# A change to a kernel

A Trainium2 kernel in raw Bass. Each change is traced through the code before it is run; then its result is given, and at the end why.

## The inputs

From the reference program:

~~~python
D_MODEL = 1024
BATCH = 1
SEQ = 512
DEPTH = 2
DEC_BATCH = 8
DEC_SEQ = 8
PAST_LEN = 4096
PAGE_SIZE = 128
N_A_LAYERS = DEPTH // 2
N_B_LAYERS = DEPTH - N_A_LAYERS
D_RNN = D_MODEL
RG_BLOCKS = 8
RG_BLOCK_W = D_RNN // RG_BLOCKS
CONV_W = 4
RG_C = 8.0
HEAD_DIM = 64
N_HEADS = D_MODEL // HEAD_DIM
N_KV_HEADS = 4
GROUP = N_HEADS // N_KV_HEADS
WINDOW = 128
ROPE_THETA = 10000.0
N_KEYS = 128
N_EXPERTS = N_KEYS * N_KEYS
PEER_HEADS = 8
PEER_TOPK = 16
D_KEY = 256
PEER_CHUNK = 128
EPS = 1e-6
kernel_name = 'yoco_rglru_swa_sink_peer_step'
_drawn_inputs = setup_inputs
def setup_inputs(seed: int = 0) -> dict:
    key = jax.random.key(seed)
    ks = jax.random.split(key, 32)
    f32 = jnp.float32
    def nrm(k, shape, scale):
        return jax.random.normal(k, shape, f32) * scale
    def gain(k, shape):
        return 1.0 + 0.02 * jax.random.normal(k, shape, f32)
    na, nb = N_A_LAYERS, N_B_LAYERS
    a0 = jax.random.uniform(ks[10], (na, D_RNN), f32, 0.9, 0.999)
    return {
        'x_prompt': nrm(ks[0], (BATCH, SEQ, D_MODEL), 1.0),
        'x_sample': nrm(ks[1], (DEC_BATCH, DEC_SEQ, D_MODEL), 1.0),
        'state_conv': nrm(ks[2], (na, DEC_BATCH, CONV_W - 1, D_RNN), 1.0),
        'state_h': nrm(ks[3], (na, DEC_BATCH, D_RNN), 0.5),
        'cache_k': nrm(ks[4], (DEC_BATCH, WINDOW, N_KV_HEADS, HEAD_DIM), 1.0),
        'cache_v': nrm(ks[5], (DEC_BATCH, WINDOW, N_KV_HEADS, HEAD_DIM), 1.0),
        'rg_norm': gain(ks[6], (na, D_MODEL)),
        'rg_w_in': nrm(ks[7], (na, D_MODEL, 2 * D_RNN), D_MODEL ** -0.5),
        'rg_conv_w': nrm(ks[8], (na, CONV_W, D_RNN), CONV_W ** -0.5),
        'rg_conv_b': nrm(ks[9], (na, D_RNN), 0.02),
        'rg_wa': nrm(ks[11], (na, RG_BLOCKS, RG_BLOCK_W, RG_BLOCK_W), RG_BLOCK_W ** -0.5),
        'rg_ba': nrm(ks[12], (na, D_RNN), 0.02),
        'rg_wx': nrm(ks[13], (na, RG_BLOCKS, RG_BLOCK_W, RG_BLOCK_W), RG_BLOCK_W ** -0.5),
        'rg_bx': nrm(ks[14], (na, D_RNN), 0.02),
        'rg_lambda': jnp.log(a0) - jnp.log1p(-a0),
        'rg_w_out': nrm(ks[15], (na, D_RNN, D_MODEL), D_RNN ** -0.5),
        'kv_norm': gain(ks[16], (D_MODEL,)),
        'w_kv': nrm(ks[17], (D_MODEL, 2 * N_KV_HEADS * HEAD_DIM), D_MODEL ** -0.5),
        'attn_norm': gain(ks[18], (nb, D_MODEL)),
        'w_q': nrm(ks[19], (nb, D_MODEL, N_HEADS * HEAD_DIM), D_MODEL ** -0.5),
        'sinks': nrm(ks[20], (nb, N_HEADS), 1.0),
        'w_o': nrm(ks[21], (nb, N_HEADS * HEAD_DIM, D_MODEL), (N_HEADS * HEAD_DIM) ** -0.5),
        'ffn_norm': gain(ks[22], (DEPTH, D_MODEL)),
        'peer_wq': nrm(ks[23], (DEPTH, D_MODEL, PEER_HEADS * D_KEY), D_MODEL ** -0.5),
        'peer_subkeys': nrm(ks[24], (DEPTH, 2, N_KEYS, D_KEY // 2), (D_KEY // 2) ** -0.5),
        'peer_u': nrm(ks[25], (DEPTH, N_EXPERTS, D_MODEL), D_MODEL ** -0.5),
        'peer_v': nrm(ks[26], (DEPTH, N_EXPERTS, D_MODEL), 0.1),
        'final_norm': gain(ks[27], (D_MODEL,)),
    }
def setup_inputs(seed=0):
    import zlib
    import numpy as np
    out = dict(_drawn_inputs(seed))
    spreads = {}
    factors = {'rg_ba': 8.0,
     'rg_bx': 7.859,
     'kv_norm': 2.856,
     'attn_norm': 8.0,
     'sinks': 12.006,
     'ffn_norm': 5.47,
     'final_norm': 9.624}
    for name, (base, spread) in spreads.items():
        noise = np.random.default_rng([zlib.crc32(name.encode()), seed]).standard_normal(out[name].shape)
        drawn = base * np.exp(spread * noise) if base else spread * noise
        out[name] = __import__('jax').numpy.asarray(drawn.astype(out[name].dtype))
    for name, factor in factors.items():
        out[name] = (out[name] * factor).astype(out[name].dtype)
    return out
~~~

## The kernel

This version passes the check below. Parts that the changes do not touch are left out, as marked.

~~~python
from contextlib import ExitStack
import concourse.bass as bass
from concourse import mybir
F32 = mybir.dt.float32
F32R = mybir.dt.float32r
U32 = mybir.dt.uint32
ALU = mybir.AluOpType
ACT = mybir.ActivationFunctionType
X = mybir.AxisListType.X
P = 128
D = 1024
NC = D // P
TP, NB, TS = 512, 8, 8
T = TP + NB * TS
# ... lines 15 to 18 left out
GRP = NH // NKV
WIN = 128
NQB = TP // WIN
PH, TOPK = 8, 16
KEYS = 128
DN = 384
ND = DN // P
GB = 32
NGB = DN // GB
NA = KEYS * DN // TP
SMP = NB * TS
S0 = SMP
S1 = P
ROWS = 8
GATH = 2 * (S0 + S1)
EPS = 1e-6
BIG = -3.0e38
C_ID, C_IOTA, C_FOLD = 0, P, 2 * P
C_COS = C_FOLD + SMP
C_SIN = C_COS + T
C_MP = C_SIN + T
# ... lines 40 to 48 left out
P_SINK = P_H0 + NC * NB
P_SKS = P_SINK + NH
P_SK = P_SKS + 1
P_N = P_SK + 4 * KEYS
# ... lines 53 to 57 left out
    if w in (W_A, W_X):
        return D_A + NC * (w - W_A + 1)
    return w + 1 + 2 * (NC - 1)
# ... lines 61 to 94 stand in the diff
def after(name, l, n):
    return PER_LAYER[name] * l + n
class Chain:
    def __init__(self, eng, sem):
        self.eng, self.sem, self.n = eng, sem, 0
    def did(self, ins):
        ins.then_inc(self.sem, 1)
        self.n += 1
    def settle(self):
        self.eng.wait_ge(self.sem, self.n)
class Span:
    def __init__(self, nc, at, end):
        self.nc, self.at, self.end = nc, at, end
    def take(self, name, shape, dt=F32):
        size = 4
        for n in shape[1:]:
            size *= n
        t = self.nc.alloc_sbuf_tensor_at(name, shape, dt, offset=self.at, align_bytes=32)
        self.at += -(-size // 32) * 32
        assert self.at <= self.end, (name, self.at, self.end)
        return t
SB_LO, SB_HI = 16512, 229344
def decoder(nc, xin, consts, params, wts, wv, stconv, kcT, kc, vc, uT, u, v,
            yT, convP, hOut, kNew, vNewP, vNewS, kKeep, vKeep, convS, gate_dram, s_dram):
    with ExitStack() as ctx:
        sems = {}
        def sem(name):
            if name not in sems:
                sems[name] = ctx.enter_context(nc.semaphore(name))
            return sems[name]
        ps = ctx.enter_context(nc.psum_tensor("ps", [P, 8, 512], F32))
# ... lines 126 to 128 left out
        prm = base.take("prm", [P, P_N])
# ... lines 130 to 142 left out
        ident = cst[:, C_ID:C_ID + P]
        iota = cst[:, C_IOTA:C_IOTA + P]
        fold = cst[:, C_FOLD:C_FOLD + SMP]
        st = Span(nc, x_at, xn_at)
        ig = st.take("ig", [P, NC, T])
        dec = st.take("dec", [P, NC, T])
        st = Span(nc, free_at, SB_HI)
# ... lines 150 to 157 left out
        st = Span(nc, x_at, xn_at)
# ... lines 159 to 161 left out
        st = Span(nc, free_at, SB_HI)
# ... lines 163 to 172 left out
        st = Span(nc, rot_at, wv_at)
        pss = st.take("pss", [P, NB, WIN + TS])
        pssT = st.take("pssT", [P, NB, P])
        st = Span(nc, wv_at, SB_HI)
# ... lines 177 to 180 left out
        st = Span(nc, free_at, SB_HI)
        rowsB = st.take("rowsB", [P, ROWS // 2, D])
        phid = st.take("phid", [P, S0 + S1])
        pick = st.take("pick", [P, S0 + S1], U32)
        pgate = st.take("pgate", [P, S0 + S1])
        sring = st.take("sring", [P, 4, 2, DN])
        slotT = st.take("slotT", [P, 3, DN])
        slot = st.take("slot", [P, 2, 3, P])
        exs = st.take("exs", [P, 2, PH])
        top_at = st.at
        sv = st.take("sv", [P, 4, 2 * PH, TOPK])
        si = st.take("si", [P, 4, 2 * PH, TOPK], U32)
        svS = st.take("svS", [P, PH, TOPK])
        siS = st.take("siS", [P, PH, TOPK], U32)
        cv = st.take("cv", [P, PH, TOPK])
        ci = st.take("ci", [P, PH, TOPK], U32)
        cab = st.take("cab", [P, 2, PH, TOPK], U32)
        cabf = st.take("cabf", [P, 2, PH, TOPK])
        cand = st.take("cand", [P, PH, TOPK * TOPK])
        cand2 = st.take("cand2", [P, PH, TOPK * TOPK])
        gblk_at = st.at
        gblk = st.take("gblk", [P, 2, KEYS, GB])
        st = Span(nc, top_at, gblk_at)
        hotA = st.take("hotA", [P, HOTS, KEYS])
# ... lines 205 to 214 stand in the diff
        more_at = st.at
        raw2 = st.take("raw2", [P, 4, NC, P])
        low2 = Span(nc, more_at, SB_HI).take("low2", [P, 4, NC, P], F32R)
        rowsA = Span(nc, xn_at, free_at).take("rowsA", [P, ROWS // 2, D])
        st = Span(nc, x_at, xn_at)
        ytok = st.take("ytok", [P, ND, D])
# ... lines 221 to 229 left out
        def halves(lo):
            return ps[:, lo:lo + 2, 0:H2]
        def two(ap):
            return ap.rearrange("p (h t) -> p h t", h=2)
        def sbank(u):
            return ps[:, 4 * (u % 2):4 * (u % 2) + 2, :]
        def dbank(d):
            return 2 * (d % 2)
        def wide(b):
            return ps[:, b:b + 2, :].rearrange("p b n -> p (b n)")
# ... lines 240 to 246 stand in the diff
        block = ctx.enter_context(nc.Block())
        @block.sync
        def _(spq):
            for h in range(2):
                spq.dma_start(xT[:, 4 * h:4 * h + 4], xin[:, 4 * h:4 * h + 4]).then_inc(sem(f"x_loaded{h}"), 16)
            spq.dma_start(prm[:, :], params).then_inc(sem("params_loaded"), 16)
            def load_weights(lo, hi):
                for w in range(lo, hi):
                    if w - 2 in (W_A, W_X):
                        spq.wait_ge(sem("tile_done"), tiles_made(w - 2))
                    elif w >= 2:
                        spq.wait_ge(sem("w_split"), splits_made(w - 2))
                    spq.dma_start(raw[:, w % 2], wts[w]).then_inc(sem(f"w_loaded{w % 2}"), 16)
            def experts(l):
                w_end, d_end = (W_K, W_N)[l], (D_K, D_N)[l]
                def load_gates(g):
                    spq.dma_start(gt[:, g % 2], gate_dram[l].rearrange("b p (g n) -> p b g n", n=GE * GB)[:, :, g]
# ... lines 264 to 307 left out
            spq.wait_ge(sem("d_free"), D_A)
            spq.dma_start(convP, xpre[:, :, TP:TP + CW - 1]).then_inc(sem("states_out"), 16)
# ... lines 310 to 323 left out
            spq.dma_start(kNew, kR[:, :, TP - WIN:T]).then_inc(sem("out_done"), 16)
# ... lines 325 to 337 left out
        def _(pool):
# ... lines 339 to 342 left out
            def split_weights(lo, hi):
                for w in range(lo, hi):
# ... lines 345 to 357 left out
                    if W_PQ0 <= w < W_K or w >= W_PQ1:
                        pool.wait_ge(sem("qh_ready"), w + 1 - (W_PQ0 if w < W_K else W_PQ1 - 2 * PH))
# ... lines 360 to 365 left out
                    pool.wait_ge(sem("wh_ready"), n + 1 - (2 * PH if w >= W_K else 0))
# ... lines 367 to 376 left out
                    pool.wait_ge(sem("row_used"), after("row_used", l, k - ROWS + 1))
# ... lines 378 to 399 left out
        def _(act):
# ... lines 401 to 413 left out
            def high_weight(l, f):
# ... lines 415 to 417 left out
                act.activation(high[:, w % 2], raw[:, w % 2], ACT.Copy).then_inc(sem("qh_ready"), 1)
            def split_x(k):
                for c in range(NC):
                    act.wait_ge(sem("x_whole"), k * NC + c + 1)
                    act.activation(xh[:, c], xn[:, c], ACT.Copy).then_inc(sem("xh_ready"), 1)
            def rg_lru():
# ... lines 424 to 429 left out
                for f in range(NC):
                    act.wait_ge(sem("tile_done"), D_IN + f + 1)
                    act.activation(two(gate[:, f]), halves(dbank(f)), ACT.Gelu_apprx_tanh
                                   ).then_inc(sem("d_free"), 1)
                act.wait_ge(sem("pad_ready"), 1)
                act.wait_ge(sem("st_loaded"), 16)
                for f in range(NC):
# ... lines 437 to 439 left out
                    act.activation(xpre[:, f, CW - 1:CW - 1 + H2], ps[:, b, 0:H2], ACT.Copy)
                    act.activation(xpre[:, f, CW - 1 + H2:CW - 1 + TP], ps[:, b + 1, 0:TP - H2], ACT.Copy
                                   ).then_inc(sem("pre_copied"), 1)
                    act.activation(xpreS[:, f, :, CW - 1:],
                                   ps[:, b + 1, TP - H2:H2].rearrange("p (b s) -> p b s", b=NB),
                                   ACT.Copy).then_inc(sem("d_free"), 1)
                for k, (d0, dst, bias) in enumerate(((D_A, rg, P_BA), (D_X, ig, P_BX))):
                    for f in range(NC):
                        act.wait_ge(sem("tile_done"), d0 + f + 1)
                        act.activation(two(dst[:, f]), halves(dbank(d0 + f)), ACT.Sigmoid,
                                       bias=prm[:, bias + f:bias + f + 1]).then_inc(sem("d_free"), 1)
                act.wait_ge(sem("d_free"), D_OUT)
# ... lines 452 to 462 left out
                split_x(X_OUT)
            def queries(l):
# ... lines 465 to 473 stand in the diff
                    if f + 2 < 2 * PH:
# ... lines 475 to 483 stand in the diff
                copy_scores(2 * PH - 1)
            def high_tile(l, m):
                if m < KEYS:
                    act.wait_ge(sem(f"t_loaded{m % 4}"), 16 * (l * KEYS // 4 + m // 4 + 1))
                else:
                    act.wait_ge(sem(f"v_loaded{m % 8}"), 16 * (l * KEYS // 8 + (m - KEYS) // 8 + 1))
                if m >= 3:
                    act.wait_ge(sem("mm_done"), after("mm_done", l, m - 2))
                elif m:
                    act.wait_ge(sem("tile_done"), (D_K, D_N)[l] - 2 + m)
                act.activation(high[:, (m + 2) % 3], tile_raw(m), ACT.Copy).then_inc(sem("hi_ready"), 1)
            def hidden(l):
# ... lines 496 to 499 left out
                def copy_slots(t):
                    act.wait_ge(sem("turned"), after("turned", l, t + 1))
                    act.activation(slotT[:, :, t * P:(t + 1) * P],
                                   ps[:, TURN, 0:3 * P].rearrange("p (a t) -> p a t", a=3),
                                   ACT.Copy).then_inc(sem("slot_ready"), 1)
                def weigh_ones(g):
                    act.wait_ge(sem("ones_made"), after("ones_made", l, g + 1))
                    for i in range(4):
                        n, k = 4 * g + i, (4 * g + i) % HOTS
                        ins = act.activation(hotB[:, k], hotB[:, k], ACT.Copy, scale=slotT[:, 2, n:n + 1])
                    ins.then_inc(sem("hot"), 1)
                def copy_gates(g):
                    b = g * 4 // GB
                    if g * 4 % GB == 0 and b >= 2:
                        act.wait_ge(sem(f"g_stored{b % 2}"), after("g_stored", l, 16 * (b // 2)))
                    act.wait_ge(sem("g_done"), after("g_done", l, g + 1))
                    act.activation(gblk[:, b % 2, :, g * 4 % GB:g * 4 % GB + 4],
                                   ps[:, 2 + g % 2, :].rearrange("p (t k) -> p k t", t=4),
                                   ACT.Copy).then_inc(sem("g_copied"), 1)
                def store_gates(b):
                    act.wait_ge(sem("g_copied"), after("g_copied", l, (b + 1) * GB // 4))
# ... lines 521 to 523 left out
                for m in range(KEYS):
                    p = m // 2
                    act.wait_ge(sem("mm_done"), after("mm_done", l, m + 1))
                    if m % 2 == 0 and p >= 4:
# ... lines 528 to 556 stand in the diff
                    if n >= 3:
                        act.wait_ge(sem("mm_done"), after("mm_done", l, KEYS + n - 2))
                    act.activation(hh[:, n % 3], sring[:, n // 2 % 4, n % 2], ACT.Copy
# ... lines 560 to 562 left out
                for n in range(KEYS):
                    if n + 2 < KEYS:
                        high_hidden(n + 2)
                    if n + 3 < KEYS:
                        high_tile(l, KEYS + n + 3)
                    if n == PHID1_AT:
                        act.wait_ge(sem("row_used"), after("row_used", l, S0 + S1))
                        act.activation(phid[:, S0:], phid[:, S0:], ACT.Gelu).then_inc(sem("phid_ready"), 1)
                act.wait_ge(sem("mm_done"), after("mm_done", l, 2 * KEYS))
                for c in (0, 2):
                    act.activation(ytok[:, c], wide(YC[c]), ACT.Copy).then_inc(sem("y_copied"), 1)
# ... lines 574 to 584 left out
            def attention():
# ... lines 586 to 603 left out
                for u in range(NQB * NKV):
# ... lines 605 to 607 left out
                    act.activation(prT[:, u % 2].rearrange("p (b j) k -> p b (j k)", b=2), ps[:, 2:4, :],
                                   ACT.Copy).then_inc(sem("prT_ready"), 1)
# ... lines 610 to 616 left out
                act.activation(pssN[:, :, :].rearrange("p (b j) k -> p b (j k)", b=2), ps[0:TS, 6:8, :],
                               ACT.Copy).then_inc(sem("pssT_ready"), 1)
# ... lines 619 to 632 left out
        def _(dve):
# ... lines 634 to 659 left out
            def add_residual(d0):
                for f in range(NC):
                    dve.wait_ge(sem("tile_done"), d0 + f + 1)
                    dve.tensor_tensor(two(xT[:, f]), two(xT[:, f]), halves(dbank(d0 + f)), ALU.add
                                      ).then_inc(sem("d_free"), 1)
            def rg_lru():
# ... lines 666 to 684 left out
                for f in range(NC):
                    dve.wait_ge(sem("pre_copied"), f + 1)
                    dve.wait_ge(sem("d_free"), D_IN + NC + f + 1)
# ... lines 688 to 703 left out
                for f in range(NC):
                    dve.wait_ge(sem("d_free"), D_X + f + 1)
# ... lines 706 to 735 left out
                chain.did(dve.tensor_copy(hlast[:, :, 0:1], rg[:, :, TP - 1:TP]))
                dve.tensor_copy(hlast[:, :, 1:1 + NB],
                                rg[:, :, TP:T].rearrange("p c (b s) -> p c b s", b=NB)[:, :, :, TS - 1]
                                ).then_inc(sem("hlast_ready"), 1)
                add_residual(D_OUT)
                dve.wait_ge(sem("d_free"), D_PQ0)
# ... lines 742 to 748 stand in the diff
                chain.settle()
                for t in range(4):
                    chain.did(dve.max_index(si[:, t, j, 0:8], sv[:, t, j, 0:8], b[:, t]))
                    chain.did(dve.match_replace(sc2[:, t], sv[:, t, j, 0:8], b[:, t], BIG))
                chain.settle()
                for t in range(4):
                    ins = dve.max(sv[:, t, j, 8:16], sc2[:, t])
                    if t < 3:
                        chain.did(ins)
                ins.then_inc(sem("sc_read"), 1)
                chain.settle()
# ... lines 760 to 782 stand in the diff
                    nonlocal rows_done
                    for k in range(rows_done, min(rows_done + n, GATH)):
                        c = k % (S0 + S1)
                        row = row_slot(k)
                        if k == S0 + S1:
                            dve.wait_ge(sem("phid_ready"), after("phid_ready", l, 1))
                            chain.did(dve.tensor_tensor(phid[:, 0:S0], phid[:, 0:S0], pgate[:, 0:S0], ALU.mult))
                            chain.settle()
                        if k == S0 + S1 + S0:
                            dve.wait_ge(sem("phid_ready"), after("phid_ready", l, 2))
                            chain.did(dve.tensor_tensor(phid[:, S0:], phid[:, S0:], pgate[:, S0:], ALU.mult))
                            dve.wait_ge(sem("row_used"), after("row_used", l, k))
                            chain.did(dve.tensor_copy(accS0[:, :], wide(ACC)))
                            chain.settle()
                        dve.wait_ge(sem(f"row_loaded{k % ROWS}"), 16 * (GATH // ROWS * l + k // ROWS + 1))
                        if k < S0 + S1:
                            if k == 0:
                                dve.wait_ge(sem("xs_done"), after("xs_done", l, 1))
                            dve.scalar_tensor_tensor(row, row, 1.0, wide(XS0 if k < S0 else XS1), ALU.mult, ALU.mult,
                                                     accum_out=phid[:, c:c + 1]).then_inc(sem("row_used"), 1)
                        elif c in (0, S0):
                            dve.tensor_scalar(wide(ACC), row, phid[:, c:c + 1], None, ALU.mult
                                              ).then_inc(sem("row_used"), 1)
                        else:
                            dve.wait_ge(sem("row_used"), after("row_used", l, k))
                            dve.scalar_tensor_tensor(wide(ACC), row, phid[:, c:c + 1], wide(ACC), ALU.mult, ALU.add
                                                     ).then_inc(sem("row_used"), 1)
                    rows_done = min(rows_done + n, GATH)
                def by_head(ap):
                    return ap.rearrange("p (h k) -> p h k", k=TOPK)
                def best_pairs(svt, sit, nh, g, ex, ia, ib, free=None, between=None):
                    c, c2 = cand[:, 0:nh], cand2[:, 0:nh]
                    s4 = svt.rearrange("p (h a) k -> p h a k", a=2)
                    sif, sb = keyP[:, 0:2 * nh * TOPK], by_head(sbP[:, 0:nh * TOPK])
                    chain.did(dve.tensor_copy(sb, s4[:, :, 1]))
                    chain.did(dve.tensor_copy(by_head(sif), sit))
                    chain.settle()
                    chain.did(dve.tensor_tensor(
                        c.rearrange("p h (i j) -> p h i j", i=TOPK),
                        s4[:, :, 0].unsqueeze(3).broadcast_to([P, nh, TOPK, TOPK]),
                        sb.unsqueeze(2).broadcast_to([P, nh, TOPK, TOPK]), ALU.add))
                    chain.settle()
                    for h in range(nh):
                        chain.did(dve.max(cv[:, h, 0:8], c[:, h]))
                        if g and h % 4 == 3:
                            dots(1)
                    chain.settle()
                    for h in range(nh):
                        chain.did(dve.max_index(ci[:, h, 0:8], cv[:, h, 0:8], c[:, h]))
                        chain.did(dve.match_replace(c2[:, h], cv[:, h, 0:8], c[:, h], BIG))
                        if g and h % 2:
                            dots(1)
                    chain.settle()
                    for h in range(nh):
                        chain.did(dve.max(cv[:, h, 8:16], c2[:, h]))
                        if g and h % 4 == 3:
                            dots(1)
# ... lines 840 to 842 left out
                    if free:
                        dve.wait_ge(sem(free[0]), free[1])
                    dve.tensor_tensor(ex, cv[:, 0:nh], cv[:, 0:nh, 0:1].broadcast_to([P, nh, TOPK]),
# ... lines 846 to 852 stand in the diff
                    chain.did(dve.tensor_scalar(cab[:, 1, 0:nh], ci[:, 0:nh], TOPK - 1, None, ALU.bitwise_and))
                    chain.settle()
                    for a in range(2):
                        chain.did(dve.tensor_copy(cabf[:, a, 0:nh], cab[:, a, 0:nh]))
                    chain.settle()
                    f4 = sif.rearrange("p (h a k) -> p h a k", a=2, k=TOPK)
                    eq = [b_.rearrange("p h (k i) -> p h k i", k=TOPK) for b_ in (c, c2)]
                    for a in range(2):
                        chain.did(dve.tensor_tensor(
                            eq[a], cabf[:, a, 0:nh].unsqueeze(3).broadcast_to([P, nh, TOPK, TOPK]),
                            iotaP[:, 0:TOPK].unsqueeze(1).unsqueeze(1).broadcast_to([P, nh, TOPK, TOPK]),
                            ALU.is_equal))
                        dots(g)
                    chain.settle()
                    for a in range(2):
                        chain.did(dve.tensor_tensor(
                            eq[a], eq[a], f4[:, :, a].unsqueeze(2).broadcast_to([P, nh, TOPK, TOPK]),
                            ALU.mult))
                        dots(g)
                    chain.settle()
                    for a in range(2):
# ... lines 874 to 880 stand in the diff
                def normalise(n, nh, ex):
                    dve.wait_ge(sem("ex_out"), after("ex_out", l, n))
                    chain.did(dve.tensor_reduce(exs[:, 0, 0:nh], ex, X, ALU.add))
# ... lines 884 to 886 left out
                    return dve.tensor_tensor(ex, ex, exs[:, 1, 0:nh].unsqueeze(2).broadcast_to([P, nh, TOPK]),
                                             ALU.mult)
                def normalise_sparse():
                    chain.did(normalise(2, PH // 2, by_head(pgate[:, 0:S0])))
                    chain.did(normalise(2, PH, by_head(pgate[:, S0:])))
                def normalise_dense(t):
# ... lines 893 to 898 stand in the diff
                    dve.wait_ge(sem("slot_ready"), after("slot_ready", l, t + 1))
                    for g in range(t * P // 4, (t + 1) * P // 4):
                        if g >= HOTS // 4:
                            dve.wait_ge(sem("g_done"), after("g_done", l, g + 1 - HOTS // 4))
                        k = 4 * g % HOTS
                        for a, hot in enumerate((hotA, hotB)):
                            ins = dve.tensor_tensor(
# ... lines 906 to 912 stand in the diff
                    dve.wait_ge(sem(f"s_loaded{n // 2 % 4}"), 16 * (l * KEYS // 8 + n // 8 + 1))
                    dve.wait_ge(sem(f"gt_loaded{n // GE % 2}"), after("gt_loaded", l, 16 * (n // GE // 2 + 1)))
                    hb = sring[:, n // 2 % 4, n % 2].rearrange("p (b t) -> p b t", b=NGB)
                    dve.tensor_tensor(hb, hb, gt[:, n // GE % 2, :, n % GE * GB:(n % GE + 1) * GB], ALU.mult
# ... lines 917 to 922 left out
                    dve.wait_ge(sem("consts_loaded"), 16)
                def low_tile(m):
# ... lines 925 to 946 stand in the diff
                for n in range(3):
                    gate_hidden(n)
# ... lines 949 to 951 left out
                dots(DOTS_UP - rows_done)
                for n in range(KEYS):
                    if n + 3 < KEYS:
                        gate_hidden(n + 3)
                    dots(1)
# ... lines 957 to 959 left out
                    dots(n % 2)
                dots(GATH)
                dve.wait_ge(sem("mm_done"), after("mm_done", l, 2 * KEYS))
                dve.tensor_copy(ytok[:, 1], wide(YC[1])).then_inc(sem("y_copied"), 1)
                dve.wait_ge(sem("row_used"), after("row_used", l, GATH))
                dve.tensor_copy(accS1[:, :], wide(ACC)).then_inc(sem("a_copied"), 1)
                for k in range(NC):
                    dve.wait_ge(sem("y_turned"), after("y_turned", l, k + 1))
                    dve.tensor_tensor(xT[:, k, 0:TP], xT[:, k, 0:TP], ps[:, (2, 3, 0, 1)[k % 4], :], ALU.add
                                      ).then_inc(sem("y_added"), 1)
                dve.wait_ge(sem("fold_done"), l + 1)
                dve.tensor_tensor(xT[:, :, TP:T], xT[:, :, TP:T], ps[:, ACC, :].rearrange("p (c t) -> p c t", c=NC),
# ... lines 972 to 974 left out
            def rope(d0, n, dst):
                for f in range(n):
# ... lines 977 to 980 left out
                    dve.tensor_tensor(two(rc[:, r]), halves(dbank(d)), two(atc[:, 0:T]), ALU.mult
                                      ).then_inc(sem("d_free"), 1)
                    chain.settle()
                    dve.wait_ge(sem("d_free"), d + 1)
# ... lines 985 to 987 left out
            def attention():
# ... lines 989 to 1004 left out
                def scale_max(u):
                    n, kv = divmod(u, NKV)
                    p, m = pr[:, u % 2], sm[:, u % 2]
                    lo = 0 if n else WIN
# ... lines 1009 to 1021 left out
                    sk = prm[:, P_SINK + kv * GRP:P_SINK + (kv + 1) * GRP]
# ... lines 1023 to 1102 left out
                dve.wait_ge(sem("d_free"), D_PQ1)
# ... lines 1104 to 1114 left out
        def _(pe):
# ... lines 1116 to 1124 left out
            def project_tile(w0, d0, f, k):
                i, w, d = f % 2, w0 + f, d0 + f
                pe.wait_ge(sem("w_split"), splits_made(w))
                if d >= 2:
                    pe.wait_ge(sem("d_free"), d - 1)
# ... lines 1130 to 1137 left out
            def project(w0, d0, n, k):
                for f in range(n):
                    project_tile(w0, d0, f, k)
            def rg_gates():
                for w, d0 in ((W_A, D_A), (W_X, D_X)):
                    pe.wait_ge(sem(f"w_loaded{w % 2}"), 16 * (w // 2 + 1))
                    for f in range(NC):
                        d = d0 + f
                        pe.wait_ge(sem("xc_ready"), f + 1)
                        pe.wait_ge(sem("d_free"), d - 1)
                        for h in range(2):
                            ins = pe.matmul(ps[:, dbank(d) + h, 0:H2], raw[:, w % 2, f],
                                            xc[:, f, h * H2:(h + 1) * H2], start=True, stop=True)
                        ins.then_inc(sem("tile_done"), 1)
            def experts(l):
                w0, d0 = (W_PQ0, W_PQ1)[l], (D_PQ0, D_PQ1)[l]
                def scores(j):
                    pe.wait_ge(sem("d_free"), d0 + j + 1)
                    if j >= 2:
# ... lines 1157 to 1167 stand in the diff
                        pe.wait_ge(sem("g_up"), after("g_up", l, m - 1))
                    a, b = high[:, (m + 2) % 3], low[:, m % 4]
                    for c in range(NC):
                        for k, (w, x) in enumerate(((a, xh), (a, xl), (b, xh))):
                            ins = pe.matmul(ps[:, m % 2, 0:DN], w[:, c], x[:, c, 0:DN],
                                            start=(c == 0 and k == 0), stop=(c == NC - 1 and k == 2))
                    ins.then_inc(sem("mm_done"), 1)
                def sparse_x():
                    for e in range(2):
                        for c in range(NC):
                            pe.matmul(ps[e * SMP:(e + 1) * SMP, XS0 + c // 4, (c % 4) * P:(c % 4 + 1) * P],
                                      xn[:, c, TP:T], ident, start=True, stop=True)
                    pe.wait_ge(sem("sc_copied"), after("sc_copied", l, 2 * PH))
                    for c in range(NC):
                        ins = pe.matmul(ps[:, XS1 + c // 4, (c % 4) * P:(c % 4 + 1) * P],
                                        xn[:, c, DN:TP], ident, start=True, stop=True)
                    ins.then_inc(sem("xs_done"), 1)
                def turn(t):
                    pe.wait_ge(sem("slots"), after("slots", l, t + 1))
                    if t:
                        pe.wait_ge(sem("slot_ready"), after("slot_ready", l, t))
                    for a in range(3):
                        ins = pe.transpose(ps[:, TURN, a * P:(a + 1) * P], slot[:, t % 2, a], ident)
                    ins.then_inc(sem("turned"), 1)
                def gates(g):
# ... lines 1193 to 1195 left out
                    else:
                        pe.wait_ge(sem("row_used"), after("row_used", l, S0))
# ... lines 1198 to 1201 left out
                    ins.then_inc(sem("g_done"), 1)
                def down(n):
# ... lines 1204 to 1208 left out
                    for c in (0, 2, 1):
                        if n == 0:
                            if c == 0:
                                pe.wait_ge(sem("g_copied"), after("g_copied", l, DN // 4))
                            elif c == 2:
                                pe.wait_ge(sem("g_up"), after("g_up", l, KEYS))
                            else:
                                pe.wait_ge(sem("row_used"), after("row_used", l, S0 + S1))
# ... lines 1217 to 1222 left out
                def residual():
                    pe.wait_ge(sem("y_copied"), after("y_copied", l, 3))
                    pe.wait_ge(sem("a_copied"), after("a_copied", l, 1))
                    for k in range(NC):
                        if k >= 4:
                            pe.wait_ge(sem("y_added"), after("y_added", l, k - 3))
                        for c in range(4):
                            src = ytok[:, c, k * P:(k + 1) * P] if c < ND else accS1[:, k * P:(k + 1) * P]
                            ins = pe.transpose(ps[:, (2, 3, 0, 1)[k % 4], c * P:(c + 1) * P], src, ident)
                        ins.then_inc(sem("y_turned"), 1)
                    for c in range(NC):
                        ins = pe.matmul(ps[:, ACC, c * SMP:(c + 1) * SMP], accS0[:, c * P:(c + 1) * P], fold,
                                        start=True, stop=True)
# ... lines 1236 to 1253 stand in the diff
                    for g in groups_of(m):
                        gates(g)
                for n in range(KEYS):
                    down(n)
                residual()
            def attention():
                project(W_K, D_K, 2, X_KV)
                pe.wait_ge(sem("wv_loaded"), 16)
                for t in range(TT):
                    m = min(P, T - t * P)
# ... lines 1264 to 1271 left out
                def scores(u):
                    n, kv = divmod(u, NKV)
                    ks = max(0, n - 1) * WIN
                    lo = 0 if n else WIN
                    if u >= 2:
                        pe.wait_ge(sem("pmax"), u - 1)
                    for g in range(GRP):
                        ins = pe.matmul(sbank(u)[:, g // 2, (g % 2) * 256 + lo:(g % 2 + 1) * 256],
                                        qR[:, kv * GRP + g, n * WIN:(n + 1) * WIN],
                                        kR[:, kv, ks:(n + 1) * WIN], start=True, stop=True)
                    ins.then_inc(sem("p_scores"), 1)
# ... lines 1283 to 1302 left out
                def sample_scores():
                    pe.wait_ge(sem("pmax"), U)
                    pe.wait_ge(sem("qS_ready"), 1)
                    pe.wait_ge(sem("kc_loaded"), 16)
                    pe.wait_ge(sem("vc_loaded"), 16)
                    pe.wait_ge(sem("vnew_loaded"), 16 * NB)
                    for b in range(NB):
                        for kv in range(NKV):
                            o = sbank(b // 4)[32 * kv:32 * kv + 32, b // 2 % 2, (b % 2) * 256:(b % 2) * 256 + WIN + TS]
                            q = qS[:, b, kv * GRP:(kv + 1) * GRP].rearrange("p g s -> p (g s)")
                            pe.matmul(o[:, 0:WIN], q, kc_sb[:, b, kv], start=True, stop=True)
                            ins = pe.matmul(o[:, WIN:], q, kR[:, kv, TP + b * TS:TP + (b + 1) * TS],
                                            start=True, stop=True)
                    ins.then_inc(sem("s_scores"), 1)
# ... lines 1317 to 1354 left out
def _shape_constants():
# ... lines 1356 to 1364 left out
    c[:, C_COS:C_COS + T] = np.tile(cos, (4, 1))
# ... lines 1366 to 1373 left out
    c[:, C_FOLD:C_FOLD + SMP] = np.tile(np.eye(SMP), (2, 1))
# ... lines 1375 to 1395 left out
        np.broadcast_to(sinks, (P, NH)), np.repeat(sinks, TS).reshape(P, 1), subkeys], axis=1)
# ... lines 1397 to 1437 left out
~~~

## The check

Each version is built for the chip and then run in the instruction-level simulator with its race detector on. The run must end, and the outputs must be finite and agree with the reference within bounds. A version can fail by a data race, a semaphore race, a deadlock, NaN or inf, wrong values, a read of memory that it has not written, or a refusal by the build. The simulator fills memory that was never written with NaN and refuses most reads of bytes that still belong to an earlier tile.

## Change 1, to the kernel above

~~~diff
--- before.py
+++ after.py
@@ -61,34 +61,31 @@
 def splits_made(w):
     return w + 1 if w < W_A else w - 1
 (X_IN, X_OUT, X_F0, X_KV, X_AT, X_O, X_F1) = range(7)
-EXP_S, EXP_T = 21, (29, 41, 54)
-TURN_T = (39, 51, 68)
-GROUP0, GROUPS_PER_TILE = 56, 2
+EXP_S, EXP_T = 8, (14, 26, 39)
+TURN_T = (28, 41, 52)
+GROUP0, GROUPS_PER_TILE = 45, 1.25
 HOTS = 24
 GE = 8
-IOTA_AT = 3
 PHID0_AT, PHID1_AT = 64, 4
 DOTS_UP = 193
 def groups_of(m):
-    lo = min(max(0, m - GROUP0) * GROUPS_PER_TILE, DN // 4)
-    hi = min(max(0, m + 1 - GROUP0) * GROUPS_PER_TILE, DN // 4)
+    lo = min(int(max(0, m - GROUP0) * GROUPS_PER_TILE), DN // 4)
+    hi = min(int(max(0, m + 1 - GROUP0) * GROUPS_PER_TILE), DN // 4)
     return range(lo, hi)
 def gathers_by(m):
-    if m < 7:
+    if m < 4:
         n = 0
-    elif m < 9:
-        n = 4 * (m - 6)
-    elif m < 58:
-        n = 8 + 1.24 * (m - 8)
-    elif m < 106:
-        n = 70 + 2 * (m - 58)
+    elif m < 6:
+        n = 4 * (m - 3)
+    elif m < GROUP0:
+        n = 8 + 1.55 * (m - 5)
     else:
-        n = 166 + 1.36 * (m - 106)
-    return min(int(n), GATH)
+        n = 70 + 1.7 * (m - GROUP0)
+    return min(int(n), DOTS_UP + 3)
 PER_LAYER = {
     "mm_done": 2 * KEYS, "hi_ready": 2 * KEYS, "lo_ready": KEYS, "vlo_ready": KEYS, "g_up": KEYS, "h_mul": KEYS, "h_split": KEYS,
     "hh_ready": KEYS, "row_used": GATH, "picked": 2, "xs_done": 1, "sc_done": 2 * PH, "sc_copied": 2 * PH,
-    "sc_read": 2 * PH, "scS_read": 1, "ex_in": 2 + ND, "ex_out": 2 + ND, "turned": ND, "slot_ready": ND, "slots": ND,
+    "sc_read": 2 * PH, "scS_read": PH // 2, "ss_done": PH // 2, "ex_in": PH + PH // 2 + ND, "ex_out": 2 + ND, "turned": ND, "slot_ready": ND, "slots": ND,
     "hot": DN // 4, "ones_made": DN // 4, "iota_ready": 1, "g_done": DN // 4, "g_copied": DN // 4, "g_stored": 16 * NGB // 2, "gt_loaded": 16 * KEYS // GE // 2,
     "phid_ready": 2, "y_copied": 3, "a_copied": 1, "y_turned": NC, "y_added": NC + 1,
 }
@@ -205,10 +202,10 @@
         hotB = st.take("hotB", [P, HOTS, KEYS])
         gt = Span(nc, top_at, gblk_at).take("gt", [P, 2, NGB, GE * GB])
         st = Span(nc, gblk_at, SB_HI)
-        sc = st.take("sc", [P, 3, 4, KEYS])
+        sc = st.take("sc", [P, 6, 4, KEYS])
         sc2 = st.take("sc2", [P, 4, KEYS])
-        scS2 = st.take("scS2", [P, PH, KEYS])
-        qT = st.take("qT", [P, 3, T])
+        scS2 = st.take("scS2", [P, 2, KEYS])
+        qT = st.take("qT", [P, 6, T])
         st = Span(nc, gblk_at, SB_HI)
         hh = st.take("hh", [P, 3, DN], F32R)
         hl = st.take("hl", [P, 3, DN], F32R)
@@ -240,7 +237,7 @@
         v_tiles = v.rearrange("(l a b) d -> l a b d", l=2, b=KEYS)
         s_pairs = s_dram.rearrange("l a p n -> l (a p n)").rearrange("l (g p n) -> l g p n", p=P, n=2 * DN)
         XS0, XS1, YC = 2, 4, (2, 4, 0)
-        ACC, TURN, IOTA = 6, 6, 7
+        ACC, SCS, TURN, IOTA = 6, 6, 6, 7
         iotaP = ps[:, IOTA, 0:KEYS]
         keyP = ps[:, IOTA, KEYS:KEYS + 2 * PH * TOPK]
         sbP = ps[:, IOTA, KEYS + 2 * PH * TOPK:]
@@ -465,9 +462,9 @@
                 d0 = (D_PQ0, D_PQ1)[l]
                 def copy_scores(j):
                     act.wait_ge(sem("sc_done"), after("sc_done", l, j + 1))
-                    if j >= 3:
-                        act.wait_ge(sem("sc_read"), after("sc_read", l, j - 2))
-                    act.activation(sc[:, j % 3].rearrange("p t k -> p (t k)"), ps[:, 4 + j % 2, :], ACT.Copy
+                    if j >= 6:
+                        act.wait_ge(sem("sc_read"), after("sc_read", l, j - 5))
+                    act.activation(sc[:, j % 6].rearrange("p t k -> p (t k)"), ps[:, 4 + j % 2, :], ACT.Copy
                                    ).then_inc(sem("sc_copied"), 1)
                 for f in range(2 * PH):
                     act.wait_ge(sem("tile_done"), d0 + f + 1)
@@ -475,9 +472,10 @@
                         high_weight(l, f + 2)
                     else:
                         high_tile(l, f + 2 - 2 * PH)
-                    if f >= 3:
-                        act.wait_ge(sem("sc_done"), after("sc_done", l, f - 2))
-                    act.activation(two(qT[:, f % 3]), halves(dbank(d0 + f)), ACT.Copy).then_inc(sem("d_free"), 1)
+                    if f >= 6:
+                        act.wait_ge(sem("sc_done"), after("sc_done", l, f - 5))
+                        act.wait_ge(sem("ss_done"), after("ss_done", l, (f - 6) // 4 + 1))
+                    act.activation(two(qT[:, f % 6]), halves(dbank(d0 + f)), ACT.Copy).then_inc(sem("d_free"), 1)
                     if f:
                         copy_scores(f - 1)
                 high_tile(l, 2)
@@ -528,29 +526,29 @@
                         act.wait_ge(sem(f"s_stored{p % 4}"), 16 * (l * KEYS // 8 + p // 4))
                     act.activation(sring[:, p % 4, m % 2], ps[:, m % 2, 0:DN], ACT.Gelu
                                    ).then_inc(sem("g_up"), 1)
-                    high_tile(l, m + 3)
+                    for g in groups_of(m + 1):
+                        weigh_ones(g)
+                    for g in groups_of(m):
+                        copy_gates(g)
                     if m % 2:
                         store_pair(p)
                     if m == EXP_S:
-                        act.wait_ge(sem("ex_in"), after("ex_in", l, 2))
+                        act.wait_ge(sem("ex_in"), after("ex_in", l, PH + PH // 2))
                         act.activation(pgate[:, :], pgate[:, :], ACT.Exp).then_inc(sem("ex_out"), 2)
                     if m in EXP_T:
                         t = EXP_T.index(m)
-                        act.wait_ge(sem("ex_in"), after("ex_in", l, t + 3))
+                        act.wait_ge(sem("ex_in"), after("ex_in", l, PH + PH // 2 + t + 1))
                         act.activation(slot[:, t % 2, 2], slot[:, t % 2, 2], ACT.Exp).then_inc(sem("ex_out"), 1)
                     if m in TURN_T:
                         copy_slots(TURN_T.index(m))
                     if m == PHID0_AT:
                         act.wait_ge(sem("row_used"), after("row_used", l, S0))
                         act.activation(phid[:, 0:S0], phid[:, 0:S0], ACT.Gelu).then_inc(sem("phid_ready"), 1)
-                    done = groups_of(m).start // (GB // 4)
+                    high_tile(l, m + 3)
+                    done = groups_of(m + 1).start // (GB // 4)
                     while stored < done:
                         store_gates(stored)
                         stored += 1
-                    for g in groups_of(m + 1):
-                        weigh_ones(g)
-                    for g in groups_of(m):
-                        copy_gates(g)
             def output(l):
                 def high_hidden(n):
                     act.wait_ge(sem("h_mul"), after("h_mul", l, n + 1))
@@ -742,7 +740,7 @@
                 dve.wait_ge(sem("states_out"), 48)
                 dve.memset(mark[:, :], 0.0).then_inc(sem("x_ready"), 1)
             def stage1(l, j):
-                b = sc[:, j % 3]
+                b = sc[:, j % 6]
                 dve.wait_ge(sem("sc_copied"), after("sc_copied", l, j + 1))
                 for t in range(4):
                     chain.did(dve.max(sv[:, t, j, 0:8], b[:, t]))
@@ -760,23 +758,25 @@
                 dve.wait_ge(sem("sc_read"), after("sc_read", l, j + 1))
                 for t in range(4):
                     chain.did(dve.max_index(si[:, t, j, 8:16], sv[:, t, j, 8:16], sc2[:, t]))
-            def stage1_samples(l):
-                def scores(j):
-                    return ps[:, 6 + j // 4, (j % 4) * KEYS:(j % 4 + 1) * KEYS]
-                dve.wait_ge(sem("sc_done"), after("sc_done", l, 2 * PH))
-                for j in range(PH):
-                    chain.did(dve.max(svS[:, j, 0:8], scores(j)))
-                chain.settle()
-                for j in range(PH):
-                    chain.did(dve.max_index(siS[:, j, 0:8], svS[:, j, 0:8], scores(j)))
-                    chain.did(dve.match_replace(scS2[:, j], svS[:, j, 0:8], scores(j), BIG))
+            def stage1_samples(l, q):
+                def scores(a):
+                    return ps[:, SCS, a * KEYS:(a + 1) * KEYS]
+                best, at = svS[:, 2 * q:2 * q + 2], siS[:, 2 * q:2 * q + 2]
+                dve.wait_ge(sem("ss_done"), after("ss_done", l, q + 1))
+                for a in range(2):
+                    chain.did(dve.max(best[:, a, 0:8], scores(a)))
+                chain.settle()
+                for a in range(2):
+                    chain.did(dve.max_index(at[:, a, 0:8], best[:, a, 0:8], scores(a)))
+                    chain.did(dve.match_replace(scS2[:, a], best[:, a, 0:8], scores(a), BIG))
                 chain.settle()
                 dve.memset(mark[:, :], 0.0).then_inc(sem("scS_read"), 1)
-                for j in range(PH):
-                    chain.did(dve.max(svS[:, j, 8:16], scS2[:, j]))
-                chain.settle()
-                for j in range(PH):
-                    chain.did(dve.max_index(siS[:, j, 8:16], svS[:, j, 8:16], scS2[:, j]))
+                for a in range(2):
+                    chain.did(dve.max(best[:, a, 8:16], scS2[:, a]))
+                chain.settle()
+                for a in range(2):
+                    chain.did(dve.max_index(at[:, a, 8:16], best[:, a, 8:16], scS2[:, a]))
+                chain.settle()
             def experts(l):
                 rows_done = 0
                 def dots(n):
@@ -846,7 +846,7 @@
                                       ALU.subtract).then_inc(sem("ex_in"), 1)
                     for h in range(nh):
                         chain.did(dve.max_index(ci[:, h, 8:16], cv[:, h, 8:16], c2[:, h]))
-                        if g and h % 4 == 3:
+                        if g and h % 2:
                             dots(1)
                     chain.settle()
                     chain.did(dve.tensor_scalar(cab[:, 0, 0:nh], ci[:, 0:nh], 4, None, ALU.logical_shift_right))
@@ -874,7 +874,7 @@
                         chain.did(dve.tensor_reduce((ia, ib)[a], eq[a], X, ALU.add))
                         dots(g)
                     chain.settle()
-                def take_rows(n, lo, ns, ia, ib):
+                def take_rows(lo, ns, ia, ib):
                     chain.did(dve.tensor_scalar(ia, ia, float(KEYS), float(l * KEYS * KEYS), ALU.mult, ALU.add))
                     chain.settle()
                     dve.tensor_tensor(pick[:, lo:lo + ns], ia, ib, ALU.add).then_inc(sem("picked"), 1)
@@ -893,6 +893,7 @@
                     normalise(t + 3, PH, by_head(slot[:, t % 2, 2])).then_inc(sem("slots"), 1)
                 def dense_pairs(t, between):
                     s = slot[:, t % 2]
+                    dots(2)
                     best_pairs(sv[:, t], si[:, t], PH, 1, by_head(s[:, 2]), by_head(s[:, 0]), by_head(s[:, 1]),
                                ("turned", after("turned", l, t - 1)) if t >= 2 else None, between)
                 def one_hots(t):
@@ -906,7 +907,7 @@
                                 hot[:, k:k + 4], iotaP.unsqueeze(1).broadcast_to([P, 4, KEYS]),
                                 slotT[:, a, 4 * g:4 * g + 4].unsqueeze(2).broadcast_to([P, 4, KEYS]), ALU.is_equal)
                         ins.then_inc(sem("ones_made"), 1)
-                        dots(1)
+                        dots(2 if g % 5 < 2 else 1)
                         if g == 8:
                             normalise_dense(2)
                 def gate_hidden(n):
@@ -925,22 +926,31 @@
                     dve.wait_ge(sem("hi_ready"), after("hi_ready", l, m + 1))
                     dve.tensor_tensor(tile_low(m), tile_raw(m), high[:, (m + 2) % 3].bitcast(F32), ALU.subtract
                                       ).then_inc(sem("vlo_ready"), 1)
+                def sample_pairs(q):
+                    stage1_samples(l, q)
+                    cols = slice(q * TOPK, (q + 1) * TOPK)
+                    best_pairs(svS[:, 2 * q:2 * q + 2], siS[:, 2 * q:2 * q + 2], 1, 0, by_head(pgate[:, cols]),
+                               by_head(slot[:, 0, 0, cols]), by_head(slot[:, 0, 1, cols]))
+                def last_tile_pairs(h):
+                    cols = slice(h * TOPK, (h + 1) * TOPK)
+                    best_pairs(sv[:, 3, 2 * h:2 * h + 2], si[:, 3, 2 * h:2 * h + 2], 1, 0,
+                               by_head(pgate[:, S0 + h * TOPK:S0 + (h + 1) * TOPK]),
+                               by_head(slot[:, 1, 0, cols]), by_head(slot[:, 1, 1, cols]))
+                dve.wait_ge(sem("iota_ready"), after("iota_ready", l, 1))
                 for j in range(2 * PH):
                     stage1(l, j)
-                stage1_samples(l)
-                chain.settle()
-                dve.wait_ge(sem("iota_ready"), after("iota_ready", l, 1))
-                s = slot[:, 0]
-                ia, ib = s[:, 0, 0:S0], s[:, 1, 0:S0]
-                best_pairs(svS[:, :], siS[:, :], PH // 2, 0, by_head(pgate[:, 0:S0]), by_head(ia), by_head(ib))
-                take_rows(0, 0, S0, ia, ib)
-                s = slot[:, 1]
-                ia, ib = s[:, 0], s[:, 1]
-                best_pairs(sv[:, 3], si[:, 3], PH, 1, by_head(pgate[:, S0:]), by_head(ia), by_head(ib))
-                take_rows(1, S0, S1, ia, ib)
+                    if j % 2:
+                        chain.settle()
+                        last_tile_pairs(j // 2)
+                    if j % 4 == 0 and j:
+                        sample_pairs(j // 4 - 1)
+                sample_pairs(PH // 2 - 1)
+                take_rows(0, S0, slot[:, 0, 0, 0:S0], slot[:, 0, 1, 0:S0])
+                take_rows(S0, S1, slot[:, 1, 0], slot[:, 1, 1])
                 dense_pairs(0, normalise_sparse)
                 dense_pairs(1, lambda: normalise_dense(0))
                 dense_pairs(2, lambda: normalise_dense(1))
+                dots(S0 - rows_done)
                 for t in range(ND):
                     one_hots(t)
                 dots(DOTS_UP - 3 - rows_done)
@@ -1157,11 +1167,18 @@
                         pe.wait_ge(sem("sc_copied"), after("sc_copied", l, j - 1))
                     sk = prm[:, P_SK + (2 * l + j % 2) * KEYS:P_SK + (2 * l + j % 2 + 1) * KEYS]
                     for t in range(4):
-                        pe.matmul(ps[:, 4 + j % 2, t * KEYS:(t + 1) * KEYS], qT[:, j % 3, t * P:(t + 1) * P], sk,
-                                  start=True, stop=True)
-                    e, c = j // PH, j % PH
-                    pe.matmul(ps[e * SMP:(e + 1) * SMP, 6 + c // 4, (c % 4) * KEYS:(c % 4 + 1) * KEYS],
-                              qT[:, j % 3, TP:T], sk, start=True, stop=True).then_inc(sem("sc_done"), 1)
+                        ins = pe.matmul(ps[:, 4 + j % 2, t * KEYS:(t + 1) * KEYS], qT[:, j % 6, t * P:(t + 1) * P], sk,
+                                        start=True, stop=True)
+                    ins.then_inc(sem("sc_done"), 1)
+                def sample_scores(q):
+                    if q:
+                        pe.wait_ge(sem("scS_read"), after("scS_read", l, q))
+                    for j in range(4 * q, 4 * q + 4):
+                        e, a = j // 2 % 2, j % 2
+                        sk = prm[:, P_SK + (2 * l + a) * KEYS:P_SK + (2 * l + a + 1) * KEYS]
+                        ins = pe.matmul(ps[e * SMP:(e + 1) * SMP, SCS, a * KEYS:(a + 1) * KEYS],
+                                        qT[:, j % 6, TP:T], sk, start=True, stop=True)
+                    ins.then_inc(sem("ss_done"), 1)
                 def up(m):
                     pe.wait_ge(sem("lo_ready"), after("lo_ready", l, m + 1))
                     if m >= 2:
@@ -1236,18 +1253,19 @@
                     ins.then_inc(sem("fold_done"), 1)
                 if l == 0:
                     pe.wait_ge(sem("consts_loaded"), 16)
+                pe.matmul(iotaP, ident, iota, start=True, stop=True).then_inc(sem("iota_ready"), 1)
                 for f in range(2 * PH):
                     project_tile(w0, d0, f, (X_F0, X_F1)[l])
                     if f:
                         scores(f - 1)
+                    if f and f % 4 == 0:
+                        sample_scores(f // 4 - 1)
                 up(0)
                 scores(2 * PH - 1)
+                sample_scores(PH // 2 - 1)
                 up(1)
                 sparse_x()
                 for m in range(2, KEYS):
-                    if m == IOTA_AT:
-                        pe.wait_ge(sem("scS_read"), after("scS_read", l, 1))
-                        pe.matmul(iotaP, ident, iota, start=True, stop=True).then_inc(sem("iota_ready"), 1)
                     up(m)
                     if m in TURN_T:
                         turn(TURN_T.index(m))
~~~

### Trace

1. The diff in order.
 - Schedule constants: EXP_S 8, EXP_T (14, 26, 39), TURN_T (28, 41, 52), GROUP0 45 at 1.25 groups per tile; new `gathers_by`.
 - `PER_LAYER`: `scS_read` 4, new `ss_done` 4, `ex_in` 8+4+3 = 15.
 - SBUF: `sc` 3 to 6 slots, `qT` 3 to 6, `scS2` 8 to 2.
 - PSUM: `SCS` = bank 6, shared with `ACC` and `TURN`; iota in bank 7.
 - ACT: ring depth 6, order inside the `hidden` loop, new `ex_in` targets.
 - DVE: `stage1_samples(l, q)`, per-head `best_pairs`, `take_rows` without n, more `dots`.
 - PE: `scores` split, `sample_scores(q)`, iota written at the start of `experts`.

2. Space. `sc` grows 3*4*128*4 = 6144 bytes, `qT` 3*576*4 = 6912 (T = 512+64), `scS2` shrinks 6*512 = 3072. The net growth is 9984 bytes from `gblk_at`. `gblk` itself is 2*128*32*4 = 32768. The new total is 12288 + 2048 + 1024 + 13824 = 29184, which is below the 32768 that `gblk` already takes from the same `gblk_at` with the same end. It fits.

3. Overlay. Does the larger `qT` reach bytes still read by another tile? `hotA` and `gt` sit below `gblk_at`. `sc`, `sc2`, `scS2` and `qT` end inside `gblk`, first written by `copy_gates(0)`. That needs `g_done` 1, which follows `ones_made` from DVE after all its `sc` reads, and PE's `gates` come after its `qT` reads. In layer 1, `qT[0]` overwrites `gblk`, `hh` and `hl` bytes from layer 0; the down phase and residual precede through `x` of the next projection. `gblk` stores finish before the gates load and so before the down phase. This closes.

4. `qT` reuse. At f = 6 ACT waits `sc_done` 1 and `ss_done` (0//4)+1 = 1. `ss_done` 1 covers j = 0..3, issued on PE after f = 4. At f = 9: (3//4)+1 = 1, slot 3 held j = 3, covered. At f = 10: `ss_done` 2, slot 4 held j = 4, covered by q = 1, issued at PE f = 8. At f = 14: `ss_done` 3, q = 2 holds j 8..11, issued after f = 12; slot 2 held j = 8, covered. At f = 15 slot 3 held j = 9, covered.

5. Deadlock among them: q = 1 needs `scS_read` 1, from DVE `sample_pairs(0)`, run at DVE j = 4. DVE j = 4 needs `sc_copied` 5, done by ACT at f = 5 after `qT[5]`. Does ACT f = 5 need anything from q = 1? No; PE f = 5 and `scores(4)` precede PE f = 8. ACT f = 10 needs `ss_done` 2, PE at f = 8 waits `scS_read` 1: available. q = 2 at PE f = 12 waits `scS_read` 2, from DVE j = 8, which needs `sc_copied` 9, by ACT f = 9. PE must have issued `scores(8)` at f = 9, before f = 12. ACT f = 9 needs `ss_done` 1. Good. q = 3 follows `scores(15)` and waits `scS_read` 3 from DVE j = 12, `sc_copied` 13, ACT f = 13 waits `ss_done` 2. Good. PE `scores(j)` waits `d_free` d0+j+1, satisfied by ACT f = j, and `sc_copied` j-1, done by ACT at f = j-1. ACT's `copy_scores(f-1)` comes after `qT[f]`, needs `sc_done` f, which PE issues at f. PE f needs `d_free` d-1. No cycle.

6. `sample_scores` reads `qT` j up to 4q+3; PE at f = 4(q+1) has run `scores(4q+3)`, which waited on `d_free` for it. The reads are ordered. `e = j // 2 % 2` and `a = j % 2` put heads 2q and 2q+1 in partition halves, so samples of head 2q in rows 0..63 and head 2q+1 in 64..127. Formerly `e = j // PH` put heads 0..3 in the lower half and 4..7 in the upper. The consumer folds over both halves with `fold`, so any head-to-half pairing sums alike. DVE reads the full 128 partitions and `svS[:, 2q:2q+2]` gives the pair for columns q*16..q*16+15. `sk` index `j % 2` matches. Values agree.

7. Bank 6 across engines. `sample_scores` writes bank 6, DVE reads it; `ss_done` q+1 orders the read, `scS_read` the next write. `scS_read` comes from a memset after `chain.settle()` covering `match_replace` and `max_index`. Then `turn(0)` writes bank 6 at m = 28 after `slots` 1, which DVE signals much later. `ACC` in `dots` is used after `k >= S0+S1`= 192. Writes of `wide(ACC)` span banks 6 and 7! Bank 7 holds iota. `DOTS_UP` 193 with `DOTS_UP - 3 - rows_done` brings the rows to 190 after the one-hots, and k has to stay below 192 while iota is read; that count matters if `dots` inside the one-hots could exceed 192.

8. Count `dots`. `sample_pairs` and `last_tile_pairs` pass g = 0, so only `dots(0)`. `dense_pairs`: `dots(2)` plus, in `best_pairs` with nh 8, 2 + 4 + 2 + 4 (`h % 2`) + 2+2+2 = 18, so 20 each, 60 for three (with unseen lines perhaps a few more). Then `dots(S0 - rows_done)` brings 64. If rows_done exceeded 64, `min(rows_done + n, ...)` would lower `rows_done`; 60 printed leaves four spare. One-hots: 96 groups, g % 5 < 2 gives 2. For g 0..95: residues 0 and 1 occur 20 + 19 = 39 times (g = 95 has residue 0, so residue 0: 20, residue 1: 19). The sum is 96 + 39 = 135, and 64 + 135 = 199 rows. Hence k = 192..198 runs inside the one-hots.

9. Does this disagree with `dots(DOTS_UP - 3 - rows_done)`? That becomes 190 - 199 = -9: the range is `range(199, 190)`, empty, and `rows_done = min(199 - 9, 768...)` = 190. `GATH` = 2*(64+128) = 384. So rows 190 on would be processed twice. But is g local to the tile? `for g in range(t * P // 4, (t + 1) * P // 4)` is global, 0..95, so the count stands. Check the old figure: one-hots gave 96; old pairs gave 16 each, four `best_pairs` with g = 1, 64 in all, so 160, then 190. That is consistent with `DOTS_UP - 3`.

10. Follow k = 192. Rows reach 64 before g = 0. After g groups the total is 64 + g + (number with residue < 2). After 90 groups: 64 + 90 + 36 = 190. g = 90 adds 2: k = 190, 191. g = 91 adds 2: k = 192, 193. At k = 192 DVE waits `phid_ready` after 1, from ACT at m == PHID0_AT = 64: `row_used` 64, then Gelu. It then writes `wide(ACC)`, banks 6 and 7, overwriting iota in `iotaP` before g = 92..95 compare against it. The k = 192 row waits on `row_loaded0`, target 16*(192//8+1), which needs the gather of row 192.

11. Can the gather of row 192 be issued? `gathers_by` caps at `DOTS_UP + 3` = 196 during the up phase, so 192..195 come while m runs: 70 + 1.7*(m - 45) = 193 at m = 118, past 64. One-hots finish when? `groups_of(m)` takes int((m+1-45)*1.25): 96 is reached at m+1 = 122. `ones_made` for g = 91 is needed at `groups_of(m+1)`, about m = 117; g = 92 near m = 117 or 118. Row 196 and later are left to later gathers: after g = 92 (one), 93 (one), 94 (one), rows 194..196; 95 has two, 197 and 198.

12. Does the loop stall there? `ones_made` for g = 95 is signalled before its `dots`, but g = 95 comes after g = 94's `dots(1)`, row k: after g = 91, 194 rows; g = 92 does 194, g = 93 does 195, g = 94 does 196. Row 196 needs its load; the cap is 196, meaning rows 0..195 by the end of the up loop. PE `gates(95)` for m near 121 waits on `hot` for g = 95 from ACT `weigh_ones(95)`, which waits `ones_made` 96, which needs DVE past row 196. Pool's gather of row 196 lies after its up loop, whose exact waits are left out. `lo_ready` for the remaining up tiles is produced by pool and needs `hi_ready`, from ACT `high_tile(l, m + 3)`, now placed after `weigh_ones`. ACT blocked at `weigh_ones(95)` near m = 120 holds back `high_tile(123)`, so the pool cannot finish low tiles 123..127, and row 196 would not be issued. This forms a cycle, if row 196 is truly behind the tile loop.

13. Check the residue count. `g % 5 < 2` is true for 0, 1, 5, 6, ... 90, 91, 95: 19 full fives (0..94) give 38, plus g = 95 gives 39. Total 135. Before that, are the 60 dots right? `best_pairs` head loops, nh = 8: `h % 4 == 3` at 3, 7 → 2; `h % 2` → 4; 2; 4; then `dots(g)` twice, twice, twice → 6. The sum is 18. `dots(S0 - rows_done)` forces 64 regardless. So 199 is exact from the printed lines.

14. Another look at `one_hots`: `dots` sits at the group loop's level, once per group, not per `hot`: the indentation matches `ins.then_inc(...)` after the inner loop. The count holds, and even with no hang iota in bank 7 is overwritten at row 192 before g = 92.

15. Remaining places. `ex_in`: 4 sample plus 8 head `best_pairs`, each incrementing once, give 12; EXP_S waits 12, EXP_T 13..15: consistent. `picked` still rises twice. iota in layer 1 is written at the start of `experts`, after the residual chain through x. `slot[:, 0, 0, cols]` is untouched by others until `dense_pairs(0)`, after `take_rows` finishes reading on DVE.

16. Weighing. Rings, bank 6 and counts of semaphores close. The certain defect is the 199 rows against the 192 limit and the 196 gathers: DVE waits for row 196 before `ones_made` 96, ACT waits for `ones_made` 96 before `high_tile`, and the pool's low tiles wait on ACT. The stop is forecast before the wrong one-hots could reach an output; wrong values are the second possibility if the gathers run further ahead.

Verdict before the run: it deadlocks (chance of passing: 9 in 100).

### Result

The version failed with a data race.

~~~text
RaceCondition: Single-core race (core 0)
READ(ps) without proper synchronization with prior op WRITE(ps) which is DVE instruction #1341, but this READ is only synchronized with DVE instructions through #1340.
Prior Instruction I-13054 : DVE TensorScalarPtr wait:S[row_used]>=193 out=[dt.float32@ps_set+3072:[[4096, 128], [1, 1024]]] in=[dt.float32@rowsB_88_set+1024:[[4096, 128], [1, 1024]], dt.float32@phid_89_set+1:[[192, 128], [1, 1]], dt.float32@ps_set+3072:[[4096, 128], [1, 1024]]] op0=AluOpType.mult reverse0=False op1=AluOpType.add reverse1=False apply_transpose=False is_tensor_scalar_addr=False is_scalar_tensor_tensor=True is_tensor_tensor_scan=False negate_second_output=False  update:S[row_used]++1
Current Instruction I-13056 : DVE TensorTensor wait:S[g_done]>=87 out=[dt.float32@hotA_107_set+1024:[[3072, 128], [1, 512]]] in=[dt.float32@ps_set+3584:[[4096, 128], [0, 4], [1, 128]], dt.float32@slotT_93_set+368:[[1152, 128], [1, 4], [0, 128]]] op=AluOpType.is_equal 
~~~

## Trying a fix

Step 10 found it: `row_used`>=193 is row 193 writing banks 6 and 7 (3072, 1024 wide), and `g_done`>=87 is group 92 reading `iotaP` (3584). The new `dots(2 if g % 5 < 2 else 1)` must add at most 126 rows, so `rows_done` never passes 190.

~~~diff
--- before.py
+++ after.py
@@ -908,5 +908,5 @@
                                 slotT[:, a, 4 * g:4 * g + 4].unsqueeze(2).broadcast_to([P, 4, KEYS]), ALU.is_equal)
                         ins.then_inc(sem("ones_made"), 1)
-                        dots(2 if g % 5 < 2 else 1)
+                        dots(2 if g % 10 < 3 else 1)
                         if g == 8:
                             normalise_dense(2)
~~~

Residues 0 to 2 of ten occur 30 times in 96 groups, so 64 + 96 + 30 = 190: the next `dots` call adds nothing and rewinds nothing. Row 192 comes after every read of `iotaP`, and row 196 is no longer needed before `ones_made` 96. The risk is the slower row use against `gathers_by` in the eight-slot ring; by the printed rates about two rows of slack remain. A fault in layer 1 may still be hidden. Chance of passing: 80 in 100.

The patched version passed the check.

The run confirms that 64 + 96 + 30 = 190 rows clears the race and ends without a hang; it was not run on a chip. The patch cures the fault and gives up nine of the 135 rows that the change ran inside the one-hots, so the total there falls from 199 to 190. "Must add at most 126 rows" is owed to the next `dots` call; `iotaP` alone allows 128 before the reads of g = 95, the last. "About two rows of slack" rests partly on left-out pool lines. `min(rows_done + n, GATH)` still steps back on a negative n.

## Why change 1 failed

No row from 192 (`S0 + S1`) on may run before the last one-hot, because `wide(ACC)` covers `iotaP`. One row per group protected these lines before: the one-hots ended at row 160. A chip would be harmed too. Even with a wait, g = 92 would compare against accumulator data.

The trace in hindsight. Step 16 went wrong. It ranked the hang first: "The stop is forecast before the wrong one-hots could reach an output". Steps 10 and 14 already had the write of bank 7 at row 192 and the one-hot reads after it. No step asked which wait orders the read in g = 92 after row 193's write. In the printed code `one_hots` has no wait on `row_used`, and that write's only increment is on `row_used`. The pair comes before row 196, which falls due after g = 94.

The hang of step 12 was not reached in a run and rests on pool lines left out. The patched version issues no row past 189 in the one-hots, so it lacks that path.

Two figures are off. Step 9 writes 768 before it gives `GATH` as 384, and step 11 gives 193 at m = 118, where the formula gives int(194.1) = 194. Step 3 is also wrong to put `hh` and `hl` under `qT[0]`: `qT` starts 12288 + 2048 + 1024 = 15360 bytes above `gblk_at`, while `hh` and `hl` end at 2*4608 = 9216, so besides `gblk` the larger `qT` lies over `raw2` and `low2`. That slip played no part in the failure.

To carry over. When interleaved work is sped up by a count per trip, run the running total to the last trip and compare it with the index where that work starts writing a shared PSUM bank; then ask which wait orders the next read, even on the same engine.
